# A change to a kernel

A Trainium2 kernel in raw Bass. Each change is traced through the code before it is run; then its result is given, and at the end why.

## The inputs

From the reference program:

~~~python
D_MODEL = 2048
BATCH = 1
SEQ = 256
DEPTH = 2
N_A = DEPTH // 2
N_B = DEPTH - N_A
SSM_WIDTH = D_MODEL
SSM_GROUP = 16
SSM_GROUPS = SSM_WIDTH // SSM_GROUP
SSM_STATE = 64
N_HEADS = 16
N_KV = 4
HPG = N_HEADS // N_KV
HEAD_DIM = D_MODEL // N_HEADS
ATT_WIDTH = N_HEADS * HEAD_DIM
N_BRANCH = 3
CMP_LEN = 32
CMP_STRIDE = 16
SEL_LEN = 64
SEL_TOPK = 16
WINDOW = 512
WIN_QBLOCK = 128
SEL_QCHUNK = 32
SEL_BONUS = 1e3
NEG = -1e30
EPS = 1e-6
DEPTH_2 = 1
GDN_HEADS = 8
GDN_HEAD_DIM = 128
GDN_WIDTH = GDN_HEADS * GDN_HEAD_DIM
GDN_CONV = 4
GDN_CHUNK = 64
MOBA_HEADS = 8
MOBA_HEAD_DIM = 128
MOBA_WIDTH = MOBA_HEADS * MOBA_HEAD_DIM
MOBA_BLOCK = 256
MOBA_TOPK = 3
MOBA_Q_CHUNK = 16
REL_BUCKETS = 32
REL_MAX_DIST = 2048
D_FF = ((8 * D_MODEL // 3 + 255) // 256) * 256
PROJ_SPLITS = (GDN_WIDTH,) * 4 + (GDN_HEADS,) * 2 + (MOBA_WIDTH,) * 3 + (D_MODEL,) * 2
D_PROJ = sum(PROJ_SPLITS)
RMS_EPS = 1e-6
NEG_INF = -1e30
_drawn_inputs = setup_inputs
def setup_inputs(seed=0):
    out = dict(first_inputs(seed))
    for name, value in second_inputs(seed + 1).items():
        if name != "x":
            out[name + "_2"] = value
    return out
def setup_inputs(seed=0):
    import zlib
    import numpy as np
    out = dict(_drawn_inputs(seed))
    spreads = {}
    factors = {'norm_g': 8.0,
     'mod_b': 8.0,
     'ssm_lam_re': 8.0,
     'ssm_b_glu': 8.0,
     'kv_norm_g': 8.0,
     'kv_mod_b': 8.0,
     'cmp_pe': 8.0,
     'cmp_b1': 8.0,
     'cmp_b2': 26.499,
     'q_norm_w_2': 6.084,
     'k_norm_w_2': 5.703}
    for name, (base, spread) in spreads.items():
        noise = np.random.default_rng([zlib.crc32(name.encode()), seed]).standard_normal(out[name].shape)
        drawn = base * np.exp(spread * noise) if base else spread * noise
        out[name] = __import__('jax').numpy.asarray(drawn.astype(out[name].dtype))
    for name, factor in factors.items():
        out[name] = (out[name] * factor).astype(out[name].dtype)
    return out
~~~

## The kernel

This version passes the check below. Parts that the changes do not touch are left out, as marked.

~~~python
import math
from contextlib import ExitStack
import numpy as np
import concourse.bass as bass
import concourse.mybir as mybir
F32 = mybir.dt.float32
ALU = mybir.AluOpType
ACT = mybir.ActivationFunctionType
AX_X = mybir.AxisListType.X
ds = bass.ds
P = 128
T = 256
# ... lines 13 to 56 left out
MIXED = ("u", "z", "glu", "out", "kv", "q")
# ... lines 58 to 60 left out
ROWS = ("mod0", "z")
# ... lines 62 to 76 left out
TURNS = {n: 4 * k for k, n in enumerate(m for m in MIXED if m not in ROWS)}
def build(nc, t):
    ctx = ExitStack()
    with ctx:
# ... lines 81 to 106 left out
        bank = [ctx.enter_context(nc.psum_tensor(f"bank{k}", [P, 512], F32)) for k in range(RING)]
        aux = ctx.enter_context(nc.psum_tensor("aux", [P, 2048], F32))
# ... lines 109 to 133 left out
        acc_ready = sem("acc_ready")
        acc_used = sem("acc_used")
# ... lines 136 to 232 left out
        def dense(pe, name, act, kd=KD, ready=None):
# ... lines 234 to 243 left out
            if name not in TURNS:
# ... lines 245 to 310 left out
        ACC = {n: (B(1, 0, 1024) if n == "q" else E[:, 0:1024] if n == "u" else E[:, 1024:2048])
               .rearrange("p (b x n) -> p b x n", b=2, x=2) for n in TURNS}
        MOD_BANK = {n: 2 + k % 2 for k, n in enumerate(TURNS)}
        MOD_AT = {n: T if n == "u" else 0 for n in TURNS}
        def mod_pair(dve, name, i, k):
            slots, acc = mod_slots(name, i, k), ACC[name]
            dve.wait_ge(acc_used, 2 * i + TURNS[name] + k + 1)
            for n, r in slots:
                wait_landed(dve, n, r)
            s0, s1 = (n % RING for n, _ in slots)
            for j in range(KD):
                at = slice(SLOT_COLS * j, SLOT_COLS * j + SLOT_COLS)
                w, a = ring[:, s0:s1 + 1:s1 - s0, at], acc[:, k % 2]
                if j == 0:
                    nc.vector.tensor_scalar(a, w, c_act[:, j:j + 1], None, ALU.mult)
                else:
                    nc.vector.scalar_tensor_tensor(a, w, c_act[:, j:j + 1], a, ALU.mult, ALU.add)
                if j < KD - 1:
                    dve.drain()
            dve.drain().then_inc(acc_ready, 1)
            for s in (s0, s1):
                nc.vector.nop().then_inc(slot_free[s], 1)
        def mod_columns(pe, name, i, k):
# ... lines 334 to 336 left out
            pe.wait_ge(acc_ready, 2 * i + TURNS[name] + k + 1)
# ... lines 338 to 341 left out
            last.then_inc(acc_used, 1)
        def dve_mods(dve, name):
            with dve.Fori(0, 2) as i:
                for k in range(2):
                    mod_pair(dve, name, i, k)
            dve_mod_bias(dve, name)
        def dve_mod_bias(dve, name):
            dve.wait_ge(acc_used, TURNS[name] + 6)
            at = 4 * PAIRS[name]
            nc.vector.tensor_tensor(mod[:, at:at + 16], A(MOD_BANK[name], MOD_AT[name], 16), col("mod_b", at, 16), ALU.add)
            dve.drain()
# ... lines 353 to 564 left out
        def dve_residual(dve, name, out, gate):
            def body(i, k):
                if name in TURNS and k % 2 == 0:
                    mod_pair(dve, name, i, k // 2)
# ... lines 569 to 581 left out
            if name in TURNS:
                dve_mod_bias(dve, name)
# ... lines 584 to 814 left out
        def pe_mod0(pe):
            pe.nop().then_inc(acc_used, 2)
# ... lines 817 to 907 left out
        bu_used = sem("bu_used")
# ... lines 909 to 1042 left out
            nc.scalar.activation(COS[b % 2], PH, ACT.Sin, scale=TURN / 2)
            act.drain()
            nc.scalar.activation(COS[b % 2], COS[b % 2], ACT.Square)
            act.drain()
            nc.scalar.activation(COS[b % 2], COS[b % 2], ACT.Copy, scale=-2.0, bias=1.0).then_inc(trig_ready, 1)
        def z_place(b):
            m = b // 2
            i, k = m // 4, m % 4
            n, r = place("z", i, k)
            return i, k, n, m, *row_place(m)
        z_rows = bank[1][:]
        def row_place(m):
            return BASE["z"] + 4 * (m % 4 // 2) + 1 + m % 2, 2 * (m // 4)
        def act_ssm(act):
            def finish(b):
                act.wait_ge(ysum_ready, b + 1)
                nc.scalar.activation(u_all[:, b, :], u_all[:, b, :], ACT.Gelu_apprx_tanh).then_inc(y_kept, 1)
            for b in range(SBLOCKS):
                if b + 1 < SBLOCKS:
                    act_trig(act, b + 1)
                if b:
                    finish(b - 1)
                if b % 2:
                    i, k, n, m, row, turn = z_place(b)
                    s = product_ready(act, "z", i, k)
                    nc.scalar.copy(z_all[:, 2 * m:2 * m + 2, :],
                                   bank[s][:].rearrange("p (f n) -> p f n", f=2)).then_inc(slot_free[s], 1)
                    act.wait_ge(rows_ready_m, MOD0 + m + 1)
                    act.wait_ge(cols_ready, MOD0 + m)
                    nc.scalar.copy(rstd[:], z_rows[:, 0:SLOT_COLS]).then_inc(slot_free[row % RING], 1)
            finish(SBLOCKS - 1)
            act.drain()
            nc.scalar.activation(B(1), B(1), ACT.Silu).then_inc(z_kept, 1)
        def pe_ssm(pe):
            def inputs(b):
                pe.wait_ge(bu_used, b + 1)
                for r in range(2):
                    for s in range(2):
                        for k in range(4):
                            rows = slice(32 * k, 32 * k + 32)
                            at = P * (2 * s + r)
                            last = nc.tensor.matmul(A(k, P * r, P), BT[rows, b, at:at + P], u_all[rows, b, P * s:P * s + P],
                                                    start=s == 0, stop=s == 1)
                last.then_inc(bu_ready, 1)
            def outputs(b):
                pe.wait_ge(turned, b + 1)
                pe.wait_ge(z_sined, b + 1)
                if b:
                    pe.wait_ge(ysum_ready, b)
                y = bank[2][:, 0:T]
                zc, zs = planes(ZC), planes(ZS)
                for k in range(4):
                    rows = slice(32 * k, 32 * k + 32)
                    nc.tensor.matmul(y[rows, 0:P], K0[rows, 32 * b:32 * b + 32], u_all[rows, b, 0:P], start=True, stop=False)
                for m, (c, z, r) in enumerate(((CA_RE, zc, 0), (CA_RE, zs, 1), (CA_IM, zs, 0), (CA_IM, zc, 1))):
                    for k in range(4):
                        rows, at = slice(32 * k, 32 * k + 32), 32 * (4 * b + k)
                        nc.tensor.matmul(y[rows, 1:P], c[:, at:at + 32], z[:, k, r, 0:P - 1], start=False, stop=m == 3)
                for m, (c, z, r) in enumerate(((C_RE, zc, 0), (C_RE, zs, 1), (C_IM, zs, 0), (C_IM, zc, 1))):
                    for k in range(4):
                        rows, at = slice(32 * k, 32 * k + 32), 32 * (4 * b + k)
                        last = nc.tensor.matmul(y[rows, P:2 * P], c[:, at:at + 32], z[:, k, r, :], start=m == 0, stop=m == 3)
                last.then_inc(y_ready, 1)
            pe.wait_ge(u_drained, 8)
            inputs(0)
            for b in range(SBLOCKS):
                if b:
                    outputs(b - 1)
                if b and b + 1 < SBLOCKS:
                    inputs(b + 1)
                i, k, n, m, row, turn = z_place(b)
                if b % 2 == 0:
                    slot_ready(pe, "z", i, k)
                dense_piece(n % RING, hT, KD * (b % 2), KD)
                if b % 2 == 0:
                    if m:
                        old, old_turn = row_place(m - 1)
                        wait_free(pe, old + RING, old_turn)
                        mod_row_columns(rstd[:], z_rows[:, 256 + 2 * m - 2:256 + 2 * m])
                    wait_landed(pe, row, turn)
# ... lines 1123 to 1128 stand in the diff
            wait_free(pe, row + RING, turn)
            mod_row_columns(rstd[:], z_rows[:, 256 + 14:256 + 16])
        def dve_turns(dve, b):
            dve.wait_ge(turns_ready, b + 1)
            nc.vector.tensor_scalar(ROUNDED, PH, ROUND, ROUND, ALU.add, ALU.subtract).then_inc(rounded, 1)
        def dve_ssm(dve):
            v = nc.vector
            def finish(b):
                dve.wait_ge(y_ready, b + 1)
                v.scalar_tensor_tensor(u_all[:, b, :], u_all[:, b, :], col("ssm_d", b, 1), bank[2][:, 0:T],
                                       ALU.mult, ALU.add).then_inc(ysum_ready, 1)
            dve_turns(dve, 1)
            for b in range(SBLOCKS):
                z, ms, zc = planes(Z[b % 2]), planes(MS), planes(ZC)
                w = aux[:].rearrange("p (k x n) -> p k x n", k=4, x=4)[:, :, 0:2, :]
                co, si = COS[b % 2], NSIN[b % 2]
# ... lines 1145 to 1150 stand in the diff
                v.tensor_tensor(z, w, both(co), ALU.mult).then_inc(bu_used, 1)
                dve.drain()
                v.tensor_tensor(z[:, :, 0, :], z[:, :, 0, :], ms[:, :, 1, :], ALU.subtract)
                v.tensor_tensor(z[:, :, 1, :], z[:, :, 1, :], ms[:, :, 0, :], ALU.add)
                dve.drain()
                for k in range(4):
                    m = mag2[:, 4 * b + k:4 * b + k + 1].to_broadcast([P, P])
                    for r in range(2):
                        v.tensor_tensor_scan(z[:, k, r, :], m, z[:, k, r, :], 0.0, ALU.mult, ALU.add)
                if b + 2 < SBLOCKS:
                    dve_turns(dve, b + 2)
                dve.drain()
                if b:
                    finish(b - 1)
                co3 = co.rearrange("p (k n) -> p k n", k=4)
                v.tensor_tensor(zc[:, :, 0, :], z[:, :, 0, :], co3, ALU.mult)
                v.scalar_tensor_tensor(zc[:, :, 1, :], z[:, :, 1, :], -1.0, co3, ALU.mult, ALU.mult)
                dve.drain().then_inc(turned, 1)
            finish(SBLOCKS - 1)
        def dve_z_bias(dve):
            dve.wait_ge(cols_ready, MOD0 + 8)
            at = 4 * PAIRS["z"]
            nc.vector.tensor_tensor(mod[:, at:at + 16], z_rows[:, 256:272], col("mod_b", at, 16), ALU.add)
            dve.drain()
        def pool_ssm(pool):
            g = nc.gpsimd
            def turns_of(b):
                if b:
                    pool.wait_ge(trig_ready, b)
                f = turns[:, 4 * b:4 * b + 4].rearrange("p (a o) -> p a o", o=1).to_broadcast([P, 4, P])
                even = cst("iota").rearrange("p (o c s) -> p o s c", o=1, s=2)[:, :, 0, :].to_broadcast([P, 4, P])
                g.tensor_tensor(PH.rearrange("p (k n) -> p k n", k=4), f, even, ALU.mult)
                pool.drain().then_inc(turns_ready, 1)
                pool.wait_ge(rounded, b + 1)
                g.tensor_tensor(PH, PH, ROUNDED, ALU.subtract).then_inc(frac_ready, 1)
            pool.wait_ge(angle_ready, 1)
            pool.wait_ge(x_in, 32)
            pool.wait_ge(h_ready, 4)
            for b in range(2):
                turns_of(b)
            for b in range(SBLOCKS):
# ... lines 1192 to 1197 stand in the diff
                pool.drain().then_inc(z_sined, 1)
        def act_glu(act):
            s_all = tiles(B(2))
            def body(i, k):
                s = product_ready(act, "glu", i, k)
                for f in range(2):
                    at = 2 * k + f
                    o = COL["b_glu"][0] + at
                    last = nc.scalar.activation(s_all[:, ds(8 * i + at, 1), :].rearrange("p a n -> p (a n)"),
                                                bank[s][:, T * f:T * f + T], ACT.Sigmoid,
                                                bias=cols[:, ds(8 * i + o, 1)])
                last.then_inc(slot_free[s], 1)
            steps(act, "glu", body)
        def dve_glu(dve):
            for s in range(DENSE["glu"]):
                if s % 2 == 0:
                    mod_pair(dve, "glu", s // 4, s // 2 % 2)
                if s == 0:
                    dve_z_bias(dve)
                    dve.wait_ge(yz_ready, 1)
                n, r = place("glu", s // 4, s % 4)
                dve.wait_ge(slot_free[n % RING], r + n // RING + 2)
                nc.vector.tensor_tensor(B(2, 512 * s, 512), B(2, 512 * s, 512), B(1, 512 * s, 512),
                                        ALU.mult).then_inc(glu_ready, 1)
            dve_mod_bias(dve, "glu")
        def pool_glu(pool):
            pool.wait_ge(y_kept, SBLOCKS)
            pool.wait_ge(z_kept, 1)
            nc.gpsimd.tensor_tensor(B(1), B(1), B(0), ALU.mult).then_inc(yz_ready, 1)
        KC, VC, KS, KW = (B(4, 1024 * k, 1024) for k in range(4))
        v_row = E[:].rearrange("p (b t n) -> p b t n", b=2, t=TT)
        cmp_in = [[B(5, 2048 * k + 1024 * h, 1024) for h in range(2)] for k in range(2)]
        q_all = tiles(B(0))
        zn = arena[:, 4096:4 * 4096].rearrange("p (j n) -> p j n", n=T)
        hid = W[:, 0:120].rearrange("p (k n) -> p k n", k=2)
        kcT = W[:, 128:188]
        vcr = W[0:NCMP, 256:768]
        gates = small[:, 0:96].rearrange("p (t n) -> p t n", t=TT)
        qg = B(5, 0, 1024).rearrange("p (h n) -> p h n", h=4)
        vg = W[:, 1024:1536].rearrange("p (b t n) -> p b t n", b=2, t=TT)
        vcg = W[0:NCMP, 1536:1664]
        SS, PP, PT = B(5, 1024, 1024), B(5, 2048, 1024), B(5, 3072, 1024)
        mx, rc = small[:, 96:100], small[:, 100:104]
        cmp_ready = sem("cmp_ready")
        hid_act = sem("hid_act")
        cmp_out = sem("cmp_out")
        kc_kept = sem("kc_kept")
        vc_kept = sem("vc_kept")
        gates_ready = sem("gates_ready")
        gates_summed = sem("gates_summed")
        gates_raw = sem("gates_raw")
        folds_ready = sem("folds_ready")
        gate_fold, gate_rows = W[:, 1920:1984], W[:, 1664:1920]
        beta_fold, beta_rows = W[:, 1536:1568], W[:, 1280:1536]
        gates_kept = sem("gates_kept")
        group_staged = sem("group_staged")
        s_ready = sem("s_ready")
        s_shifted = sem("s_shifted")
        e_ready = sem("e_ready")
        p_ready = sem("p_ready")
        pT_ready = sem("pT_ready")
        pT_kept = sem("pT_kept")
        o_ready = sem("o_ready")
        o_used = sem("o_used")
        att_ready = sem("att_ready")
        def dve_norm1(dve):
            dve_rstd(dve, 1)
            dve_modulated(dve, tiles(B(0)), col("kv_norm_g"), KSC, KSH)
            dve_mods(dve, "kv")
            dve_modulated(dve, hT[:], col("norm_g", 16, 16), SC1, SH1)
        def act_kv(act):
            drain_to(act, "kv", tiles(B(4)))
            def body(i, k):
                s = product_ready(act, "kvrow", i, k)
                nc.scalar.copy(v_row[:, k // 2, :, SLOT_COLS * (k % 2):SLOT_COLS * (k % 2) + SLOT_COLS],
                               bank[s][:].rearrange("p (t n) -> p t n", t=TT)).then_inc(slot_free[s], 1)
            steps(act, "kvrow", body)
        def dve_cmp_in(dve):
            wait_drained(dve, "kv")
            for k, src in ((0, KC), (1, VC)):
# ... lines 1278 to 2560 left out
            pe.wait_ge(mix_ready, 1)
            pe_late_residual(pe, "out2", tiles(B(0)), o_halves, OUT2_H)
            pe_ffn(pe)
        @block.scalar
        def _(act):
            act_start(act)
            act_ssm_params(act)
            act_mean_square(act, B(2))
            act_mod0(act)
            act_u(act, 0)
            act_trig(act, 0)
            act_u(act, 4)
            act_ssm(act)
            act_glu(act)
            act_residual(act, "out", tiles(B(3)), 1)
            act_kv(act)
            act_cmp(act)
            drain_to(act, "q", q_all, ACT.Copy, SCALE)
            act_gates_raw(act)
            act_zc(act)
            act_attend(act)
            act_late_residual(act, "o", tiles(B(2)), 2)
            act_final0(act)
            for s in range(LCOUNT["gdn"]):
                act_raw(act, s)
                if s == AHEAD - 1:
                    act_beta_raw(act)
                if s == AHEAD:
                    act_beta(act)
                    act_conv(act, 0)
                if s == 3:
                    act_beta_cum(act)
                    act_beta_wide(act, 0)
                if s == 4:
                    act_beta_wide(act, 1)
                    act_beta_exps(act)
                    act_conv(act, 1)
                    act_decay(act)
                if s == 5:
                    act_qk_roots(act, 0)
                    act_qk_roots(act, 1)
                if s == 6:
                    act_conv(act, 2)
                if s == 7:
                    act_qk_roots(act, 2)
                    act_conv(act, 3)
                if s == 8:
                    act_qk_roots(act, 3)
            act_conv(act, 4)
            act_conv(act, 5)
            for s in range(LCOUNT["za"]):
                late_drain(act, "za", s, two_tiles(za, s), ACT.Silu)
            act_qkb(act)
            act_scan(act)
            act_norms(act)
            for s in range(1, LCOUNT["gb"]):
                late_keep(act, "gb", s)
                late_act(act, "gb", s - 1, two_tiles(gb_all, s - 1), ACT.Sigmoid)
            late_act(act, "gb", 3, two_tiles(gb_all, 3), ACT.Sigmoid)
            act_moba(act)
            act_mix(act)
            act_late_residual(act, "out2", tiles(B(2)), 3)
            act_ffn(act)
        @block.gpsimd
        def _(pool):
            pool_ssm(pool)
            pool_glu(pool)
            pool_squares(pool, "out")
            pool_attend(pool)
            pool_squares(pool, "o")
            pool_squares(pool, "out2")
        @block.vector
        def _(dve):
            dve_start(dve)
            dve_ssm_params(dve)
            dve.wait_ge(c_ready, 1)
            dve_ssm_matrices(dve)
            for step in range(3, STEPS):
                dve_norm0(dve, step)
            nc.vector.nop().then_inc(h_ready, 4)
# ... lines 2641 to 2647 stand in the diff
            dve_residual(dve, "out", tiles(B(3)), GT0)
            dve_norm1(dve)
            dve_cmp_in(dve)
            dve_cmp(dve)
            dve_mods(dve, "q")
            dve_zc(dve)
            dve_attend(dve)
            nc.vector.tensor_tensor(gain[:], col("final_g"), col("mix_g"), ALU.mult)
            dve_late_residual(dve, "o", tiles(B(1)), o_halves, tiles(B(2)), GT1, gain)
            dve_final0(dve)
            dve_fold_beta(dve)
            dve_conv(dve, 0)
            dve_beta(dve)
            dve_conv(dve, 1)
            dve_beta_sums(dve)
            dve_decay(dve)
            dve_conv(dve, 2)
            dve_qk(dve, 0)
            dve_qk(dve, 1)
            dve_conv(dve, 3)
            dve_qk(dve, 2)
            dve_qk(dve, 3)
            dve_heads(dve)
            dve_conv(dve, 4)
            dve_conv(dve, 5)
            dve_solve(dve)
            dve_scan(dve)
            dve_norms(dve)
            dve_qkb(dve)
            dve_moba(dve)
            dve_mix(dve)
            dve_late_residual(dve, "out2", tiles(B(0)), o_halves, tiles(B(2)), None, col("ffn_g"))
            dve_ffn(dve)
def constants():
    i = np.arange(P)
    con = {
        "ident": np.eye(P),
        "causal": np.concatenate([np.zeros((P, P)), np.where(i[None, :] <= i[:, None], 0, NEG)], 1),
        "cum": (i[:, None] // CH == i[None, :] // CH) & (i[:, None] <= i[None, :]),
        "same": i[:, None] // CH == i[None, :] // CH,
        "decay_neg": np.where((i[:, None] // CH == i[None, :] // CH) & (i[:, None] <= i[None, :]), 0, NEG),
        "strict": i[:, None] % CH < np.arange(CH)[None, :],
    }
    tok = np.arange(TT)[None, :, None] * P + i[:, None, None]
    seen = (np.arange(NCMP) * CMP_STRIDE + CMP_LEN - 1)[None, None, :] <= tok
    con["cmp_neg"] = np.where(seen, 0, NEG).reshape(P, -1)
    con["cmp_one"] = seen.reshape(P, -1)
    flips = np.concatenate([con["ident"][::-1], con["causal"][::-1, P:]], 1).astype(np.float32)
    con["iota"] = np.broadcast_to(np.arange(T), (P, T))
    con = np.concatenate([np.asarray(con[n], np.float32) for n, _ in CONSTS], 1)
    eye = np.zeros((P, 16, CH), np.float32)
    for p in range(P):
        for c in range(16):
            eye[p, c, 16 * (p % 4) + c] = 1
    dist = np.maximum(T - 1 - np.arange(512), 0)
    d = dist.astype(np.float32)
    ratio = np.log(np.maximum(d, np.float32(16)) / np.float32(16)) / np.float32(math.log(2048 / 16))
    large = np.minimum(16 + (ratio * np.float32(16)).astype(np.int32), 31)
    bucket = np.where(dist < 16, dist, large)
    onehot = (np.arange(32)[:, None] == bucket[None, :]).astype(np.float32)
    return np.ascontiguousarray(con), eye, onehot, flips
def ring_tiles(x, w_qg, w_in, kv):
    def cut(w):
        return w.reshape(-1, P, w.shape[1] // SLOT_COLS, SLOT_COLS).transpose(2, 1, 0, 3).reshape(w.shape[1] // SLOT_COLS, P, -1)
    def part(w, first, name):
        return cut(w[:, first:first + SLOT_COLS * (COUNT | LCOUNT)[name]])
    z_first = D + 48
    zs = cut(w_qg[:, z_first + D:z_first + 3 * D])
    return {
        "mod": cut(np.concatenate([x["mod_w"][0], x["kv_mod_w"], x["mod_w"][1]], 1)),
        "uk": x["ssm_w_in"][0][:, 0:D // 2].reshape(STEPS, 2, P, D // 2).transpose(0, 2, 1, 3).reshape(STEPS, P, -1),
        "u": cut(x["ssm_w_in"][0][:, D // 2:D]), "z": cut(x["ssm_w_in"][0][:, D:2 * D]),
        "glu": cut(x["ssm_w_glu"][0]), "out": cut(x["ssm_w_out"][0]),
        "kv": cut(kv[:, 0:D]), "kvrow": part(kv, D, "kvrow"),
        "cmp": x["cmp_w1"].reshape(2, CMP_LEN, P, P).transpose(0, 2, 1, 3).reshape(2, P, -1),
        "q": cut(w_qg[:, 0:D]), "zc": part(w_qg, z_first, "zc"),
        "zs": zs.reshape(2, 4, 2, P, SLOT).swapaxes(0, 1).reshape(16, P, SLOT),
        "o": cut(x["nsa_w_o"][0]), "gdn": part(w_in, 0, "gdn"), "za": part(w_in, 3072, "za"),
        "qb": part(w_in, 4112, "qb"), "kb": part(w_in, 4112 + D // 2, "kb"), "vb": part(w_in, 6160, "vb"),
        "ga": part(w_in, 7184, "ga"), "gb": part(w_in, 9232, "gb"), "gb2": part(w_in, 9232 + D // 2, "gb2"),
# ... lines 2728 to 2787 left out
~~~

## The check

Each version is built for the chip and then run in the instruction-level simulator with its race detector on. The run must end, and the outputs must be finite and agree with the reference within bounds. A version can fail by a data race, a semaphore race, a deadlock, NaN or inf, wrong values, a read of memory that it has not written, or a refusal by the build. The simulator fills memory that was never written with NaN and refuses most reads of bytes that still belong to an earlier tile.

## Change 1, to the kernel above

~~~diff
--- before.py
+++ after.py
@@ -1123,6 +1123,7 @@
                     wait_free(pe, row, turn)
                     mod_rows(row, z_rows[:, 0:SLOT_COLS])
                 if b == 0:
+                    pe.wait_ge(bu_used, 2)
                     mod_columns(pe, "u", 1, 1)
                     inputs(1)
             outputs(SBLOCKS - 1)
@@ -1145,6 +1146,8 @@
                 dve.wait_ge(trig_ready, b + 1)
                 dve.wait_ge(bu_ready, b + 1)
                 dve.wait_ge(frac_ready, min(b + 2, SBLOCKS))
+                if b == 1:
+                    dve_mod_bias(dve, "u")
                 v.tensor_tensor(ms, w, both(si), ALU.mult)
                 if b > 1:
                     dve.wait_ge(z_sined, b - 1)
@@ -1192,6 +1195,8 @@
                 if b + 2 < SBLOCKS:
                     turns_of(b + 2)
                 pool.wait_ge(turned, b + 1)
+                if b == 0:
+                    pool.wait_ge(acc_used, TURNS["u"] + 6)
                 if b:
                     pool.wait_ge(y_ready, b)
                 g.tensor_tensor(planes(ZS), planes(Z[b % 2]), both(NSIN[b % 2]), ALU.mult)
@@ -2641,7 +2646,8 @@
             dve_k0(dve)
             nc.vector.nop().then_inc(bu_used, 1)
             dve_turns(dve, 0)
-            dve_mods(dve, "u")
+            for p in range(4):
+                mod_pair(dve, "u", p // 2, p % 2)
             dve_ssm(dve)
             dve_glu(dve)
             dve.wait_ge(x_again, 32)
~~~

### Trace

1. The diff, hunk by hunk.
 - `pe_ssm`, b == 0: adds `pe.wait_ge(bu_used, 2)` before `mod_columns(pe, "u", 1, 1)`, which touches `ACC["u"]` and aux bank 2.
 - `dve_ssm`, b == 1: `dve_mod_bias(dve, "u")` now runs after three waits. It reads `A(2, 256, 16)` and writes `mod`.
 - `pool_ssm`, b == 0: adds a wait for `acc_used` >= 6 before the first write of ZS.
 - Vector block: `dve_mods(dve, "u")` becomes four unrolled `mod_pair` calls. The bias and its wait are gone from that place.

2. Are the unrolled trips the same? `p // 2, p % 2` gives (0,0), (0,1), (1,0), (1,1), the order of `Fori(0, 2)` with k inside. `acc_used` is awaited at 1, 2, 3, 4. `pe_mod0` supplies 2 and each `mod_columns` supplies 1, so four u calls end at 6. Integer i is already used by `mod_pair(dve, "glu", s // 4, ...)`. `acc_ready` and `slot_free` receive the same increments.

3. Does the new PE wait close a cycle? `bu_used` starts with 1 from the nop after `dve_k0`. The second increment is on DVE's `z = w * co` at b = 0. That needs `trig_ready` >= 1, `bu_ready` >= 1 and `frac_ready` >= 2. `inputs(0)` precedes the wait on PE and gives `bu_ready` 1. `frac_ready` 2 comes from pool's `turns_of(1)`, which needs `trig_ready` 1 (`act_trig(act, 0)`) and `rounded` 2 (`dve_turns(dve, 1)`, before the DVE loop). `z_sined` is awaited only for b > 1. None needs the blocked `mod_columns`, and `inputs(1)` behind it already waited for the same value 2.

4. Does the rest move? DVE b = 0 goes on to `dve_turns(2)` and gives `turned` 1. Pool takes `turns_of(2)` (needs `trig_ready` 2 from `act_trig(1)`, and `rounded` 3), then `turned` 1, then `acc_used` 6. PE reaches 6 at b = 0 before `outputs(0)`, so pool's `z_sined` 1 comes in time. DVE b = 1 waits for `bu_ready` 2, which PE posts after `mod_columns`, then for `acc_used` 6, already present. `finish(0)` waits for `y_ready` 1 from `outputs(0)`. No cycle is formed. At b = 2 PE needs `bu_used` 3 for `inputs(3)`'s predecessors in the usual sequence, and the last trip, b = 15, has no new wait.

5. Correction of step 4: `inputs(b + 1)` waits for `bu_used` b + 2, so it is `inputs(2)`, issued at PE b = 1, that needs 3. DVE supplies 3 at b = 1 after the bias. The conclusion stands.

6. Can PE and DVE meet in aux bank 2? `MOD_BANK["u"]` is 2 and `MOD_AT["u"]` is 256, so the modulation columns are 256:272 beside the bu columns 0:256. DVE at b = 0 reads all four banks in `ms = w * si` and `z = w * co`. The Trainium skill's PSUM page states that a PE write against a Vector read of one bank and quadrant collides even at disjoint columns. `bu_used` 2 is attached to the second read, and the Vector queue is strict FIFO, so `mod_columns` starts after both. This wait is needed now, and it is present.

7. Does the bias read collide or find lost values? `inputs(1)` starts groups in columns 0:256. The PSUM page says that `first_mm` clears bits, not data, so completed sums in 256:272 survive. DVE has `bu_ready` 2, so `inputs(1)` has finished. The next printed aux write is `inputs(2)`, held by `bu_used` 3, which follows the bias and its `drain` in DVE order. The read is exclusive.

8. What did the removed wait protect? DVE used to hold until PE had read `ACC["u"] = E[:, 0:1024]`. Now DVE's MS, Z[0] and ZC, pool's ZS, and ACT's COS[1] and NSIN[1] (through `rounded` 2) can precede that read. ZS is held by the new pool wait. ROUNDED and PH were already live beside the pairs through `dve_turns(0)`. The places of MS, Z, ZC, COS and NSIN are in omitted lines. No printed line puts any of them in E columns 0:1024.

9. Is `mod` read too early? The u columns are written at DVE b = 1. The printed `GT0` use is in `dve_residual`, much later on the same engine, and the bias ends in a drain. The omitted `dve_norm0` steps precede even the old bias, so they gain no new hazard.

10. Weighing: counts close, and no cycle or bank overlap is found. The riskiest access is PE's write to aux bank 2 beside DVE's bu reads, closed by `pe.wait_ge(bu_used, 2)`. Next is ZS, closed by `pool.wait_ge(acc_used, TURNS["u"] + 6)`. The remaining doubt is an unseen alias of E with another SSM buffer, which would be a race. The forecast is a pass.

Verdict before the run: it passes the check (chance of passing: 80 in 100).

### Result

The version passed the check.

## Why change 1 passed

A near version failed with a data race:

~~~text
PsumBankConflict: PSUM bank conflict (core 0): PE WRITE(aux) and the earlier DVE READ(aux) both use PSUM bank 6, partitions 0-31, and nothing orders them: the earlier instruction is DVE instruction #172 and engine PE is only synchronized with DVE instructions through #169.
Prior Instruction I-13794 : DVE TensorTensor out=[dt.float32@xT_set:[[4096, 128], [1, 1024]]] in=[dt.float32@aux_set:[[2048, 128], [512, 4], [1, 256]], dt.float32@W_set+512:[[2048, 128], [128, 4], [0, 2], [1, 128]]] op=AluOpType.mult  update:S[bu_used]++1
[cut]
~~~

From that version to this one:

~~~diff
--- before.py
+++ after.py
@@ -1124,4 +1124,5 @@
                     mod_rows(row, z_rows[:, 0:SLOT_COLS])
                 if b == 0:
+                    pe.wait_ge(bu_used, 2)
                     mod_columns(pe, "u", 1, 1)
                     inputs(1)
@@ -1195,4 +1196,6 @@
                     turns_of(b + 2)
                 pool.wait_ge(turned, b + 1)
+                if b == 0:
+                    pool.wait_ge(acc_used, TURNS["u"] + 6)
                 if b:
                     pool.wait_ge(y_ready, b)
~~~

The easiest place to break is aux bank 2, reported as PSUM bank 6. `MOD_BANK["u"]` is 2 and `MOD_AT["u"]` is 256, so the last `mod_columns(pe, "u", 1, 1)` writes a bank that DVE reads at b = 0 in `ms = w * si` and `z = w * co`.

In the kernel before the change, `dve_mods(dve, "u")` ended in `dve_mod_bias`, whose first line is `dve.wait_ge(acc_used, TURNS[name] + 6)`. DVE therefore read that bank only after PE's write. The change moves this wait to b = 1, and `pe.wait_ge(bu_used, 2)` orders the pair the other way. The first unit comes from the nop after `dve_k0`, the second from the `z = w * co` read.

The near version lacks this wait. Its message names PE's write to aux and DVE instruction #172, a multiply that reads four aux banks and updates `bu_used`; PE was synchronized only through #169. The message goes by bank and partitions, and the Trainium skill's PSUM page adds that two engines in one bank and quadrant collide even at disjoint columns.

No cycle forms, because of PE's work in `pe_ssm` DVE's b = 0 reads need only `inputs(0)`. The bias at b = 1 follows `bu_ready` 2 and precedes the `bu_used` 3 that releases `inputs(2)`.

The near version also lacks `pool.wait_ge(acc_used, TURNS["u"] + 6)`. The message shows nothing about that line. It likely keeps ZS off the accumulator in E; removing it alone was not run.

On a chip. No chip run of this version is shown, and a pass in the simulator leaves that open.

The trace in hindsight. The forecast was right. Step 6 decided it: it found the shared bank and the wait that closes it, and the near version's message names that pair.

Step 4 says "At b = 2 PE needs `bu_used` 3 for `inputs(3)`'s predecessors". In fact `inputs(2)`, issued at PE b = 1, needs 3; step 5 corrects this. 

Step 8 rested on left-out lines for the places of MS, Z, ZC, COS and NSIN, and step 10 kept that doubt. The clean race-detector run settles it for the simulator. The message also puts the output of the b = 0 multiply in `xT_set` and its second input in `W_set`. Step 8's reading that the pool wait guards ZS against E stays likely, since ZS's place is not printed.

To carry over. When a wait for PE is moved later on DVE, check every PSUM bank that DVE reads in between against PE's pending writes, by bank and quadrant rather than by column, and find the semaphore that now orders them.
